# A change to a kernel

A Trainium2 kernel in Tile. Each change is traced through the code before it is run; then its result is given, and at the end why.

## The inputs

From the reference program:

~~~python
D_MODEL = 1024
BATCH = 1
SEQ = 256
DEPTH = 2
GRID_W = 64
HEAD_DIM = 64
A_Q_HEADS = 8
A_KV_HEADS = 2
ROPE_THETA = 10000.0
Q_BLOCK = 128
B_HEADS = 4
WIN_R = 8
WIN_C = 16
C_HEADS = 4
CONV_K = 5
GDN_CHUNK = 64
N_EXPERTS = 32
N_GROUPS = 8
TOP_K = 2
D_EXPERT = 512
DN_ALPHA = (2 * DEPTH) ** 0.25
DN_BETA = (8 * DEPTH) ** -0.25
A_Q_W = A_Q_HEADS * HEAD_DIM
A_KV_W = A_KV_HEADS * HEAD_DIM
B_W = B_HEADS * HEAD_DIM
C_W = C_HEADS * HEAD_DIM
IN_SPLITS = (A_Q_W, A_KV_W, A_KV_W,
             B_W, B_W, B_W,
             C_W, C_W, C_W, C_W,
             C_HEADS, C_HEADS, C_HEADS, C_HEADS,
             3 * D_MODEL)
IN_VALUE_BLOCKS = (2, 5, 8)
D_IN = sum(IN_SPLITS)
kernel_name = "hybrid_gqa_natten_gdn_moe_deepnorm"
F32 = jnp.float32
_drawn_inputs = setup_inputs
def setup_inputs(seed: int = 0) -> dict:
    key = jax.random.key(seed)
    ks = jax.random.split(key, 32)
    D = D_MODEL
    def nrm(k, shape, scale):
        return jax.random.normal(k, shape, F32) * scale
    col_scale = jnp.concatenate([
        jnp.full((n,), DN_BETA if i in IN_VALUE_BLOCKS else 1.0, F32)
        for i, n in enumerate(IN_SPLITS)]) * (D ** -0.5)
    dt = jnp.exp(jax.random.uniform(ks[8], (DEPTH, 2, C_HEADS), F32, math.log(1e-3), math.log(1e-1)))
    return {
        "x": nrm(ks[0], (BATCH, SEQ, D), 1.0),
        "ln0_g": 1.0 + nrm(ks[1], (D,), 0.01),
        "ln0_b": nrm(ks[2], (D,), 0.01),
        "w_in": jax.random.normal(ks[3], (DEPTH, D, D_IN), F32) * col_scale,
        "q_norm_g": 1.0 + nrm(ks[4], (DEPTH, HEAD_DIM), 0.01),
        "k_norm_g": 1.0 + nrm(ks[5], (DEPTH, HEAD_DIM), 0.01),
        "na_rpb": nrm(ks[6], (DEPTH, B_HEADS, 2 * WIN_R - 1, 2 * WIN_C - 1), 0.02),
        "conv_w": nrm(ks[7], (DEPTH, CONV_K, 3 * C_W), CONV_K ** -0.5),
        "A_log": jnp.log(jax.random.uniform(ks[9], (DEPTH, 2, C_HEADS), F32, 1.0, 16.0)),
        "dt_bias": dt + jnp.log(-jnp.expm1(-dt)),
        "gdn_norm_g": 1.0 + nrm(ks[10], (DEPTH, HEAD_DIM), 0.01),
        "w_branch_a": nrm(ks[11], (DEPTH, A_Q_W, D), A_Q_W ** -0.5),
        "w_branch_b": nrm(ks[12], (DEPTH, B_W, D), B_W ** -0.5),
        "w_branch_c": nrm(ks[13], (DEPTH, C_W, D), C_W ** -0.5),
        "w_out": nrm(ks[14], (DEPTH, D, D), DN_BETA * D ** -0.5),
        "ln1_g": 1.0 + nrm(ks[15], (DEPTH, D), 0.01),
        "ln1_b": nrm(ks[16], (DEPTH, D), 0.01),
        "w_router": nrm(ks[17], (D, N_EXPERTS), D ** -0.5),
        "router_bias": nrm(ks[18], (N_EXPERTS,), 0.01),
        "w1": nrm(ks[19], (DEPTH, N_EXPERTS, D, D_EXPERT), D ** -0.5),
        "w3": nrm(ks[20], (DEPTH, N_EXPERTS, D, D_EXPERT), DN_BETA * D ** -0.5),
        "w2": nrm(ks[21], (DEPTH, N_EXPERTS, D_EXPERT, D), DN_BETA * D_EXPERT ** -0.5),
        "ln2_g": 1.0 + nrm(ks[22], (DEPTH, D), 0.01),
        "ln2_b": nrm(ks[23], (DEPTH, D), 0.01),
    }
def setup_inputs(seed=0):
    import zlib
    import numpy as np
    out = dict(_drawn_inputs(seed))
    spreads = {}
    factors = {'ln0_g': 3.529,
     'ln0_b': 3.622,
     'q_norm_g': 8.0,
     'k_norm_g': 8.0,
     'na_rpb': 21.942,
     'gdn_norm_g': 8.0,
     'w_branch_a': 3.1,
     'ln1_g': 3.003,
     'ln1_b': 2.896,
     'ln2_g': 3.489,
     'ln2_b': 3.156}
    for name, (base, spread) in spreads.items():
        noise = np.random.default_rng([zlib.crc32(name.encode()), seed]).standard_normal(out[name].shape)
        drawn = base * np.exp(spread * noise) if base else spread * noise
        out[name] = __import__('jax').numpy.asarray(drawn.astype(out[name].dtype))
    for name, factor in factors.items():
        out[name] = (out[name] * factor).astype(out[name].dtype)
    return out
~~~

## The kernel

This version passes the check below. Parts that the changes do not touch are left out, as marked.

~~~python
import math
from contextlib import ExitStack, contextmanager
import numpy as np
import concourse.bass as bass
import concourse.tile as tile
from concourse import mybir
from concourse._compat import with_exitstack
F32 = mybir.dt.float32
F32R = mybir.dt.float32r
BF16 = mybir.dt.bfloat16
I32 = mybir.dt.int32
AF = mybir.ActivationFunctionType
OP = mybir.AluOpType
AX = mybir.AxisListType
PSUM = bass.MemoryType.PSUM
DRAM = bass.MemoryType.DRAM
D = 1024
S = 256
DEPTH = 2
NE = 32
NG = 8
F = 512
DIN = 5648
ALPHA = (2 * DEPTH) ** 0.25
NR = 15
NL = 7
NW = 4
NU = 4
AHEAD = 5
SPLIT = 3
EVERY = 12, 2
FREED = 1
PRI = 1000
SPRI = 400
XFREE = 'bqk'
RSPAWN, RLAG = "gc0", 7.52
POOL = (1, 2, 5, 13, 14, 15, 17, 18, 21, 23, 50, 62)
LAGS = {
# ... lines 39 to 44 left out
ORDER = ("ga0", "cqk", "cz", "cv", "akv", "aq", "ga1", "bqk", "bv", "gb0", "gb1", "gc0", "gc1")
CAP = 64
BIG = 1e30
TINY = 2.0 ** -126
CONST = {}
def _tie(n):
    i = np.arange(n)
    return np.where(i[None, :] < i[:, None], 0.0, TINY).reshape(1, n * n)
# ... lines 53 to 85 left out
    cols, at = [], 0
# ... lines 87 to 92 left out
_CONSTS = _consts()
KEPT = CONST["l2f"][0]
def bcast(ap, n=128):
    return bass.AP(tensor=ap.tensor, offset=ap.offset, ap=[[0, n]] + [list(x) for x in ap.ap])
@with_exitstack
def kernel_body(ctx: ExitStack, tc: tile.TileContext, a: dict, out: bass.AP):
    nc = tc.nc
    V, G, A, T, SP = nc.vector, nc.gpsimd, nc.scalar, nc.tensor, nc.sync
    cp = ctx.enter_context(tc.tile_pool(name="cp", bufs=1))
    ps = ctx.enter_context(tc.tile_pool(name="ps", bufs=1, space=PSUM))
    dr = ctx.enter_context(tc.tile_pool(name="dr", bufs=2, space=DRAM))
    scope, stacks = {}, {}
    def open_pool(side, name):
        if side in stacks:
            stacks.pop(side).close()
        stacks[side] = ExitStack()
        scope[side] = stacks[side].enter_context(
            tc.tile_pool(name=name + side[0], bufs=1, side=side, reuse_waits="tile"))
    @ctx.callback
    def close_pools():
        for side in ("right", "left"):
            stacks.pop(side).close()
    def pinned():
        return tc.manual_schedule(engines={mybir.EngineType.PE})
    def st(shape, tag, name, bufs=1, dt=F32, side="left"):
        return scope[side].tile(list(shape), dt, tag=tag, name=name, bufs=bufs)
    PLACES = {"X": {}, "B": {"big8": 1024, "cy1": 512, "cs0": 512}, "A": {"qTA": 1024, "gcs": 512, "cy0": 512},
# ... lines 120 to 128 left out
    BANKS = {"acc": 3, "one": 1, "s": 4}
    def bank(tag, name, shape=(128, 512)):
        return ps.tile(list(shape), F32, tag=tag, name=name, bufs=BANKS[tag])
    def tt(eng, o, x, y, op):
        return eng.tensor_tensor(out=o, in0=x, in1=y, op=op).ins
    def ts(eng, o, x, s1, op0, s2=None, op1=None):
        if op1 is None:
            eng.tensor_scalar(out=o, in0=x, scalar1=s1, scalar2=None, op0=op0)
        else:
            eng.tensor_scalar(out=o, in0=x, scalar1=s1, scalar2=s2, op0=op0, op1=op1)
    def stt(o, x, s, y, op0, op1):
        return V.scalar_tensor_tensor(out=o, in0=x, scalar=s, in1=y, op0=op0, op1=op1)
    clock = [0.0]
    def mm(o, l, r, start, stop):
        ins = T.matmul(o, l, r, start=start, stop=stop, skip_group_check=True).ins
        n = int(np.prod(r.shape[1:])) * (4 if r.dtype == F32 else 1)
        clock[0] += (0.66 if l.shape[-1] < 128 and n < 1024 else 1.0) * (n / 2400 + 0.015)
        return ins
    def tp(o, i):
        T.transpose(o, i, ident)
        clock[0] += 0.22
    def split(hi, lo, src, eng=V):
        return A.copy(hi, src).ins, eng.tensor_tensor(out=lo, in0=src, in1=hi.bitcast(F32), op=OP.subtract).ins
    def mm3(o, l, r, start, stop):
        (lh, ll), (rh, rl) = l, r
        mm(o, lh, rh, start, False)
        mm(o, lh, rl, False, False)
        mm(o, ll, rh, False, stop)
    cst = cp.tile([128, KEPT], F32, name="cst")
    def C(n):
        at, k = CONST[n]
        return cst[:, at:at + k] if at < KEPT else scope["cst"][:, at - KEPT:at - KEPT + k]
    def new_unit(x, name):
        return st((128, 1024), x, f"{x}_{name}", NW if x == "w" else NU, dt=F32 if x == "w" else F32R)
# ... lines 163 to 177 left out
    mhalf = cp.tile([128, 16], F32, name="mhalf")
    before, ones = (cp.tile([128, 128], BF16, name=n) for n in ("before", "ones"))
    rbias = cp.tile([128, NE], F32, name="rbias")
    h = cp.tile([128, 2, D], F32, name="h")
    hv = h.rearrange("p t (q k) -> p t k q", k=8)
    def rsqrt(o, x, scale, eps, n):
        with tc.high_priority(offset=PRI):
            ts(V, o, x, scale, OP.mult, eps, OP.add)
            return G.tensor_tensor(out=o, in0=o, in1=mhalf[:, :n], op=OP.pow)
    def bn(t, j, src=None):
        return V.bn_stats(out=scope["stats"][t][:, 6 * j:6 * j + 6],
                          in_=src[j] if src else h[:, t, j * 512:(j + 1) * 512]).ins
    def statistics(t, src=None, eps=1e-5, first=0):
        bs, mv = scope["stats"][t][:, :12], scope["stats"][t][:, 12:16]
        for j in range(first, 2):
            bn(t, j, src)
        V.bn_aggr(out=mv[:, 0:2], in_=bs)
        scope["rsqrt"] = rsqrt(mv[:, 2:3], mv[:, 1:2], 1.0, eps, 1)
        return mv
    def layernorm(t, gg, gb, src=None, eps=1e-5):
        normalise(t, gg, gb, statistics(t, src, eps), src)
    def centred(t, n, gg, mv, src=None):
        hs = h[:, t, n * 512:(n + 1) * 512]
        stt(hs, src[n] if src else hs, mv[:, 0:1], gg[:, n * 512:(n + 1) * 512], OP.subtract, OP.mult)
    def shifted(t, n, gb, mv):
        hs = h[:, t, n * 512:(n + 1) * 512]
        scope["normalised"] = stt(hs, hs, mv[:, 2:3], gb[:, n * 512:(n + 1) * 512], OP.mult, OP.add).ins
    def normalise(t, gg, gb, mv, src=None):
        for n in range(2):
            centred(t, n, gg, mv, src)
        for n in range(2):
            shifted(t, n, gb, mv)
    def stream(srcs, first, beside):
        loaded, ready = [], []
        def load():
            src, name = srcs[len(loaded)]
            k, n = src.shape[1:]
            w = (first.pop("w", None) or new_unit("w", name))[:, :k * n].rearrange("p (k f) -> p k f", k=k)
            SP.dma_start(w, src)
            loaded.append(w)
            beside(len(loaded))
        def cut():
            i = len(ready)
            w, name = loaded[i], srcs[i][1]
            k, n = w.shape[1:]
            u = [(first.pop(x, None) or new_unit(x, name))[:, :k * n].rearrange("p (k f) -> p k f", k=k)
                 for x in ("uh", "ul")]
            with tc.high_priority(offset=SPRI) if i >= SPLIT else ExitStack():
                made = split(u[0], u[1], w, G if i in POOL else V)
            ready.append(u)
            return made
        at = [0]
        def take():
            i = at[0]
            at[0] += 1
            for _ in range(2):
                while len(loaded) < min(len(srcs), i + AHEAD, len(ready) + NW):
                    load()
                while len(ready) < min(len(loaded), i + SPLIT):
                    cut()
            return ready[i]
# ... lines 239 to 241 left out
    def mixer(l, fetch, norm):
        gap, mix, gc, ym, units = scope["mixer"]
        sides, done = [], set()
        def spawn(name, gen, lag=0.0):
            sides.append([clock[0] + lag, name, gen, 0])
        def step(x):
            try:
                lag = next(x[2])
            except StopIteration:
                sides.remove(x)
                done.add(x[1])
                return
            if lag is None:
                lag = LAGS[x[1]][x[3]]
                x[3] += 1
            x[0] = clock[0] + lag
        def pump():
            for x in list(sides):
                if x[0] <= clock[0]:
                    step(x)
        def wait(name):
            while name not in done:
                x = min(sides, key=lambda x: x[0])
                clock[0] = max(clock[0], x[0])
                step(x)
        wi = a["w_in"][l]
        srcs = []
        def want(name, c0, w):
            for u in range(4):
                srcs.append((wi[256 * u:256 * u + 256, c0:c0 + w].rearrange("(k p) f -> p k f", p=128),
                             f"{name}{l}{u}"))
        COLS = {"cqk": (1536, 512), "cz": (2304, 272), "cv": (2048, 256), "akv": (512, 256), "aq": (0, 512),
# ... lines 274 to 279 left out
        NK = {"a": 4, "b": 2, "c": 2}
# ... lines 281 to 291 left out
        at = 0
# ... lines 293 to 306 left out
        def of(n, *shape):
            names = "abcd"[:len(shape)]
            w = where[n][:, :int(np.prod(shape))]
            if len(shape) == 1:
                return w
            return w.rearrange(f"p ({' '.join(names)}) -> p {' '.join(names)}", **dict(zip(names, shape)))
        def free(*gs):
            freed.update(gs)
            fetch_freed(FREED)
        def fetch_freed(n=NR):
            while n and places and places[0] in freed:
                places.pop(0)
                fetch()
                n -= 1
        take, cut = stream(srcs, units, lambda i: fetch_freed(int(len(srcs) - i >= EVERY[0] or i % EVERY[1] == 0)))
        def turn_in(t):
            ts_ = slice(t * 128, (t + 1) * 128)
            for j in range(2):
                b = bank("s", f"tp{l}{t}{j}")
                for k in range(4):
                    tp(b[:, k * 128:(k + 1) * 128], h[:, t, (4 * j + k) * 128:(4 * j + k + 1) * 128])
                bv = b.rearrange("p (k s) -> p k s", k=4)
                scope["turned"] = split(th[:, 4 * j:4 * j + 4, ts_], tl[:, 4 * j:4 * j + 4, ts_], bv)
# ... lines 330 to 344 left out
        def act(k, t=None):
            s = slice(0, S) if t is None else slice(t * 128, (t + 1) * 128)
            return th[:, k, s], tl[:, k, s]
        x8 = lambda ap: ap.rearrange("p (x d) -> p x d", d=64)
        first = scope["rsqrt"].ins
        cw, al, gn, wr = of("cw", 6, 5), of("al", 2, 8), of("gn", 3, 64), of("wr", 8, NE)
# ... lines 351 to 425 left out
        def chan(bs, uh, ul, u, k, m0, n):
            for m in range(n):
                c = slice((m0 + m) * 128, (m0 + m + 1) * 128)
                mm3(bs[m // 2][:, (m % 2) * S:(m % 2 + 1) * S], (uh[:, k, c], ul[:, k, c]),
                    act(2 * u + k), u == 0 and k == 0 and m % 2 == 0, u == 3 and k == 1)
# ... lines 431 to 475 left out
        def key_line(bs):
            for t in range(2):
                A.copy(vA[:, t], bs[t][:, 128:256])
                norm_rope(bs[t][:, :128], t, 2, 1, kA[:, t, :, 0], f"k{l}{t}")
                A.copy(kA[:, t, :, 1], kA[:, t, :, 0])
            yield
            b = bank("s", f"kTA{l}")
            for g_ in range(2):
                for t in range(2):
                    tp(b[:, g_ * 256 + t * 128:g_ * 256 + (t + 1) * 128], kA[:, t, g_].rearrange("p a d -> p (a d)"))
            A.copy(kT.rearrange("p g s -> p (g s)"), b)
# ... lines 487 to 499 left out
        def delta_line(vbank, zb):
# ... lines 501 to 516 left out
            def dh(ap8):
                return ap8.rearrange("p (d h) -> p d h", d=2)[:, :, None, :].to_broadcast([128, 2, 2, 4])
# ... lines 519 to 538 left out
            E = [E01[:, 0], E01[:, 1], E2m[:, 0]]
# ... lines 540 to 565 left out
            for i, (d, tri, lc) in enumerate(((0, "trif", "l2f"), (0, "strf", "l3f"), (1, "trib", "l2b"))):
                R = Rs[i]
# ... lines 568 to 630 left out
            Z = of("big7", 2, 8, 64)
# ... lines 632 to 655 left out
            d1 = dr.tile([16, 128, 16], F32, tag="d1", name=f"d1{l}")
# ... lines 657 to 671 left out
            d2 = dr.tile([2, 16, 128, 16], F32, tag="d2", name=f"d2{l}")
# ... lines 673 to 677 left out
            X = of("big5", 16, 64)
            Y = of("big6", 16, 64)
# ... lines 680 to 686 left out
            def mats(o, lt, rt):
                for x in range(8):
                    for c2 in range(2):
                        p0 = c2 * 64
                        mm(o[p0:p0 + 64, x * 64:x * 64 + 64], lt[p0:p0 + 64, x], rt[p0:p0 + 64, x], True, True)
# ... lines 692 to 734 left out
            def omm(l_, r_, t, c2, col, w):
                mm(ob[c2 * 64:c2 * 64 + 64, t * 256 + col:t * 256 + col + w], l_, r_, c2 not in started, True)
                started.add(c2)
# ... lines 738 to 815 left out
        def scores(heads, name):
            bs = [bank("s", f"s_{name}{hp}") for hp in range(2)]
            for t in range(2):
                for b, (q, k, _) in zip(bs, heads):
                    mm(b[:, t * 256:(t + 1) * 256], q[:, t * 128:(t + 1) * 128], k, True, True)
            return bs
# ... lines 822 to 836 left out
        def turn(pr, name):
            b = bank("s", f"pT_{name}")
            for kt in range(2):
                for t in range(2):
                    tp(b[:, kt * 256 + t * 128:kt * 256 + (t + 1) * 128], pr[:, t, kt * 128:(kt + 1) * 128])
            A.copy(pr.rearrange("p k s -> p (k s)"), b)
            return pr
        def values(br, m, pTs, vs):
            b = bank("s", f"o_{br}{l}{m}")
            for kt in range(2):
                for hp in range(2):
                    mm(b[hp * 64:hp * 64 + 64, :256], vs[hp][:, kt], pTs[hp][:, kt], kt == 0, kt == 1)
            split(yT[br][0][:, m], yT[br][1][:, m], b[:, :256])
# ... lines 850 to 867 left out
        def pair_a(m):
            g_ = m // 2
            return ([(qTA[p:p + 64, m], kT[p:p + 64, g_], None) for p in (0, 64)],
                    [vA[:, :, g_ * 64:g_ * 64 + 64]] * 2)
        bqk, vB = of("qA", 2, 2, S), of("kA", 2, 256)
        def pair_b(m):
            ub = of("ub", 2, 6, 64)
            with tc.issue_after(first):
                G.dma_start(ub, a["rpb"][l][:, 2 * m:2 * m + 2])
            def bias(i):
                return lambda t: ub[:, i, 2 - 2 * t:6 - 2 * t].rearrange("p a b -> p (a b)")
            return ([(bqk[p:p + 64, 0, m], bqk[p:p + 64, 1, m], bias(i)) for i, p in enumerate((0, 64))],
                    [vB[:, :, (2 * m + i) * 64:(2 * m + i) * 64 + 64] for i in range(2)])
        def attention_line():
            while not {"key", "query"} <= done:
                yield 1.0
            yield from attention("a", [lambda m=m: pair_a(m) for m in range(4)])
            while "b" not in done:
                yield 1.24
            yield from attention("b", [lambda m=m: pair_b(m) for m in range(2)])
            free("H")
        gth = {("a", n): mix[:, :, n * 512:(n + 1) * 512] for n in range(2)}
        def projections():
            for i, n in enumerate(ORDER):
# ... lines 892 to 895 left out
                if n == "cqk":
# ... lines 897 to 903 left out
                    conv(1, bs[1])
                elif n == "cz":
                    zb = [bank("acc", f"cz{l}{t}") for t in range(2)]
                    for u in range(4):
                        uh, ul = take()
                        for k in range(2):
                            for t in range(2):
                                mm3(zb[t][:, :272], act(2 * u + k, t), (uh[:, k], ul[:, k]),
                                    u == 0 and k == 0, u == 3 and k == 1)
                            yield
                elif n == "cv":
                    vbank = bank("acc", f"cv{l}")
                    for u in range(4):
# ... lines 917 to 920 left out
                    spawn("delta", delta_line(vbank, zb))
                elif n == "akv":
                    spawn("key", key_line((yield from token_major(n, 256))))
                elif n == "aq":
                    spawn("query", query_line((yield from token_major(n, 512))))
                elif n == "bqk":
                    bs = [bank("acc", f"bqk{l}{i}") for i in range(2)]
                    for u in range(4):
# ... lines 929 to 932 left out
                    for i in range(2):
                        A.copy(bqk[:, i].rearrange("p m s -> p (m s)"), bs[i])
                elif n == "bv":
                    bs = yield from token_major(n, 256)
                    for t in range(2):
# ... lines 938 to 949 left out
        def merge(br):
            nk = NK[br]
            w = 1024 // nk
            for u in range(nk):
                uh, ul = take()
                for t in range(2):
# ... lines 956 to 963 left out
                    if br != "a":
                        tt(G if br == "b" or t else V, mix[:, t, sl], mix[:, t, sl], x, OP.add)
                    if br == "c" and u == 1 and t == 0:
                        turn_mix(0)
                    yield
        def turn_mix(half):
            for k in (4 * half, 4 * half + 2):
                b = bank("s", f"tpm{l}{k}")
                for j in range(2):
                    for t in range(2):
                        tp(b[:, j * 256 + t * 128:j * 256 + (t + 1) * 128], mix[:, t, (k + j) * 128:(k + j + 1) * 128])
                bv = b.rearrange("p (k s) -> p k s", k=2)
                m = slice(k % 4, k % 4 + 2)
                A.mul(mh[half][:, m], bv, 0.5)
                stt(ml[half][:, m], bv, 0.5, mh[half][:, m].bitcast(F32), OP.mult, OP.subtract)
        def project():
            bs = [[bank("one" if t and n else "acc", f"wo{l}{t}{n}") for n in range(2)] for t in range(2)]
            def products(us, u, n, t):
                for k in range(2):
                    kk = 2 * u + k
                    tok = slice(t * 128, (t + 1) * 128)
                    mm3(bs[t][n], (mh[u // 2][:, kk % 4, tok], ml[u // 2][:, kk % 4, tok]), (us[0][:, k], us[1][:, k]), kk == 0, kk == 7)
            for u in range(2):
                for n in range(2):
                    us = take()
                    for t in range(2):
                        products(us, u, n, t)
                        yield
                    if u == 0 and n == 0:
                        turn_mix(1)
                        for i, name in enumerate(("ln1_g", "ln1_b")):
# ... lines 995 to 997 left out
            lgs = []
            fold = gap[:, :NE]
            V.tensor_reduce(out=fold, in_=ident.rearrange("p (j e) -> p e j", e=NE), axis=AX.X, op=OP.add)
            def residual(t, n):
                hs = h[:, t, n * 512:(n + 1) * 512]
                stt(hs, hs, ALPHA, bs[t][n], OP.mult, OP.add)
            def turn_out(t, j):
                b = bank("s", f"hx{l}{t}{j}")
                for k in range(4):
                    tp(b[:, k * 128:(k + 1) * 128], h[:, t, (4 * j + k) * 128:(4 * j + k + 1) * 128])
                A.copy(hx[:, t, 4 * j:4 * j + 4], b.rearrange("p (k s) -> p k s", k=4))
            def logits(t, j):
                if j == 0:
                    lgs.append(bank("s", f"lt{l}{t}"))
                for i in range(4):
                    mm(lgs[t][i * NE:(i + 1) * NE, :128], gwr[:, 4 * j + i], hx[:, t, 4 * j + i], j == 0, j == 1)
            def scaled(t, mv):
                part = gap[:, 64 + t * 128:192 + t * 128]
                copied = A.copy(part, lgs[t][:, :128]).ins
                lgs[t] = bank("s", f"lg{l}{t}")[:, :NE]
                scope["chosen"] = mm(lgs[t], part, fold, True, True)
                stt(lgs[t], lgs[t], mv[:, 2:3], bwr, OP.mult, OP.add)
                A.activation(lgs[t], lgs[t], AF.Exp, scale=-1.0)
                return copied
# ... lines 1022 to 1055 left out
            for i, op in ((0, OP.mult), (1, OP.add)):
                tt(G, hs, hs, mix[:, i, 512:], op)
            scope["logits"] = lgs
        spawn("attention", attention_line())
        for _ in projections():
# ... lines 1061 to 1065 left out
            if br == "c":
                wait("delta")
            for _ in merge(br):
                pump()
        for _ in project():
            pass
        fetch_freed()
    def fetcher(l):
        todo = []
        for e in range(NE + 1):
            if e < NE:
                for i in range(2):
                    for n in ("w1", "w3"):
                        todo.append((a[n][l][e].rearrange("(p k) f -> p k f", k=8)[:, 4 * i:4 * i + 4], f"{n}{l}{e}{i}"))
            if e:
                for i in range(2):
                    todo.append((a["w2"][l][e - 1][256 * i:256 * i + 256].rearrange("(p k) f -> p k f", k=2),
                                 f"w2{l}{e - 1}{i}"))
        got, at, lefts = [], [0], {}
        def left(j):
            return st((128, 2048), f"wl{j}", f"wl{l}{j}{len(got)}")
        def fetch(limit=NR):
            i = len(got)
            if i < min(limit, len(todo)):
                src, name = todo[i]
                right = i % (NR + NL) < NR
                j = i % (NR + NL) - NR
                w = st((128, 2048), "wr", name, NR, side="right") if right else lefts.pop(j, None) or left(j)
                w = w.rearrange("p (k f) -> p k f", k=src.shape[1])
                for k in [slice(0, None)] if i + 1 < len(todo) else [slice(0, 1), slice(1, 2)]:
                    SP.dma_start(w[:, k], src[:, k])
                got.append(w)
        def slab():
            at[0] += 1
            while len(got) < at[0]:
                fetch(at[0])
            return got[at[0] - 1]
        return fetch, slab, lambda js: lefts.update((j, left(j)) for j in js)
    def moe(l, fetch, slab, reserve):
        P, W, X, PT, ops, hid, hidT = {}, {}, {}, {}, {}, {}, {}
        new = {"P": lambda q: st((128, 2, 4, 64), "P", f"P{l}{q}", dt=F32R),
               "W": lambda p: st((128, 2, 2, 64), "W", f"W{l}{p}", 2),
               "PT": lambda p: st((128, 256), "PT", f"PT{l}{p}", dt=F32R),
               "hid": lambda e: st((128, 256), "hid", f"hid{l}{e}"),
               "hidT": lambda e: st((128, 2, 128), "hidT", f"hidT{l}{e}")}
        X[2] = st((128, 8, 2, 64), "xg", f"xg{l}2")
        W[0], W[1], P[0], PT[0] = (new[n](p) for n, p in (("W", 0), ("W", 1), ("P", 0), ("PT", 0)))
        rt = st((128, 288), "rt", f"rt{l}")
        scratch = st((128, 2048), "op", f"rs{l}")
        hid[0], hidT[0] = (new[n](0) for n in ("hid", "hidT"))
        fl = st((128, 1), "fl", f"fl{l}", dt=I32)
        reserve((1, 0, 2, 3))
        hs = [st((128, 2, 8, 128), n, f"{n}{l}", dt=F32R) for n in ("hh", "hl")]
        reserve((4, 5, 6))
        for _ in range(NL):
            fetch(NR + NL)
        def transpose_h(hx, t, name):
            for j in range(2):
                b = bank("s", f"{name}{t}{j}")
                for k in range(4):
                    for i in range(2):
                        mm(b[:, k * 128:(k + 1) * 128], hs[i][:, t, 4 * j + k].bitcast(F32), ident, i == 0, i == 1)
                A.copy(hx[:, 4 * j:4 * j + 4], b.rearrange("p (k s) -> p k s", k=4))
        pin = pinned()
        pin.__enter__()
        yb = [[bank("one" if t and n else "acc", f"my{l}{t}{n}") for n in range(2)] for t in range(2)]
        def start(t, n):
            mm(yb[t][n], ident, h[:, t, n * 512:(n + 1) * 512], True, False)
        with tc.issue_after(scope["chosen"]):
            start(0, 0)
            start(0, 1)
            start(1, 0)
            start(1, 1)
        for j in range(2):
            for t in range(2):
                k = slice(4 * j, 4 * j + 4)
                split(hs[0][:, t, k], hs[1][:, t, k], hv[:, t, k], G)
        comb, pos = (rt[:, 64 * i:64 * i + 64].rearrange("p (t e) -> p t e", t=2) for i in range(2))
        s, sel, loss = (scratch[:, 64 * i:64 * i + 64].rearrange("p (t e) -> p t e", t=2) for i in range(3))
        both = scratch[:, 192:224].bitcast(BF16).rearrange("p (t e) -> p t e", t=2)
        d4 = scratch[:, 256:512].rearrange("p (g i j) -> p g i j", i=4, j=4)
        d8 = scratch[:, 512:640].rearrange("p (t i j) -> p t i j", i=8, j=8)
        sm = rt[:, 128:].rearrange("p (a b) -> p a b", a=10)
        hi, lo = (sm[:, 2 * i:2 * i + 2].rearrange("p a b -> p (a b)").rearrange("p (x c) -> p x c", c=2)
                  for i in range(2))
        m1, ml, gs, ge = (sm[:, 4 + i] for i in range(4))
        r2 = sm[:, 8]
        slotw = r2[:, 12:14]
        for t in range(2):
            ts(V, s[:, t], scope["logits"][t], 1.0, OP.add)
        V.reciprocal(s, s)
        tt(V, sel, s, rbias[:, None, :].to_broadcast([128, 2, NE]), OP.add)
        gv = sel.rearrange("p t (g c) -> p (t g) c", c=4)
        pairs = lambda ap, n: (ap[:, :, None, :].to_broadcast([128, ap.shape[1], n, n]),
                               ap[:, :, :, None].to_broadcast([128, ap.shape[1], n, n]))
        tie = lambda d, n: C("tie").rearrange("p (i j) -> p i j", j=8)[:, None, :n, :n].to_broadcast([128, d.shape[1], n, n])
        tt(V, hi, gv[:, :, 0::2], gv[:, :, 1::2], OP.max)
        tt(V, lo, gv[:, :, 0::2], gv[:, :, 1::2], OP.add)
        tt(V, m1, hi[:, :, 0], hi[:, :, 1], OP.add)
        tt(V, ml, lo[:, :, 0], lo[:, :, 1], OP.max)
        tt(V, gs, m1, ml, OP.max)
        tt(V, d4, *pairs(gv, 4), OP.subtract)
        tt(V, d8, *pairs(gs.rearrange("p (t g) -> p t g", t=2), 8), OP.subtract)
        beaten = tt(V, d8, d8, tie(d8, 8), OP.is_ge)
        V.tensor_reduce(out=ge.rearrange("p (t g) -> p t g", t=2), in_=d8, axis=AX.X, op=OP.max)
        with tc.issue_after(beaten):
            tt(V, d4, d4, tie(d4, 4), OP.is_ge)
        V.tensor_reduce(out=loss.rearrange("p t (g c) -> p (t g) c", c=4), in_=d4, axis=AX.X, op=OP.add)
        stt(both.rearrange("p t (g c) -> p (t g) c", c=4), loss.rearrange("p t (g c) -> p (t g) c", c=4), 1.5,
            ge[:, :, None].to_broadcast([128, 16, 4]), OP.is_lt, OP.is_gt)
        b = bank("s", f"rk{l}")
        mm(b[:, 0:32], before, both[:, 0], True, True)
        mm(b[:, 32:64], ones, both[:, 0], True, False)
        mm(b[:, 32:64], before, both[:, 1], False, True)
        mm(b[:, 64:96], ones, both[:, 0], True, False)
        ranked = mm(b[:, 64:96], ones, both[:, 1], False, True)
        rkv = b[:, 0:64].rearrange("p (t e) -> p t e", t=2)
        stt(pos, rkv, 1.0, both, OP.add, OP.mult)
        pin.__exit__(None, None, None)
        def general():
            flag = nc.values_load(fl[0:1, 0:1], min_val=0, max_val=S)
            with tc.If(flag > CAP):
                hy = st((128, 8, 128), "xg", f"hy{l}")
                w = st((128, 2, 256), "P", f"ow{l}")
                u = st((128, 256), "hid", f"ou{l}")
                over = sm[:, 9, 0:1]
                with tc.For_i(0, NE) as e:
                    def part(n, i):
                        view = "o (k p) f -> p (o k) f" if n == "w2" else "o (p k) f -> p (o k) f"
                        src = a[n][l][bass.ds(e, 1)].rearrange(view, p=128)
                        per = src.shape[2] // 256
                        G.dma_start(w[:, i % 2], src[:, i // per, i % per * 256:i % per * 256 + 256])
                        return w[:, i % 2]
                    for t in range(2):
                        stt(over, pos[:, t, bass.ds(e, 1)], CAP + 0.5, comb[:, t, bass.ds(e, 1)], OP.is_gt, OP.mult)
                        transpose_h(hy, t, f"hy{l}")
                        b1, b3 = (bank("s", f"o{i}{l}{t}") for i in (1, 3))
                        for b, n in ((b1, "w1"), (b3, "w3")):
                            for i in range(16):
                                mm(b[:, i % 2 * 256:i % 2 * 256 + 256], hy[:, i // 2], part(n, i), i == 0, i > 13)
                        for half in range(2):
                            f = slice(half * 256, half * 256 + 256)
                            A.activation(u, b1[:, f], AF.Tanh, scale=0.5)
                            stt(u, u, 1.0, b1[:, f], OP.add, OP.mult)
                            stt(u, u, over, b3[:, f], OP.mult, OP.mult)
                            bt = bank("s", f"ot{l}{t}{half}")
                            for k in range(2):
                                tp(bt[:, k * 128:(k + 1) * 128], u[:, k * 128:(k + 1) * 128])
                            A.copy(u, bt[:, :256])
                            for i in range(8):
                                k, n = i // 4, i % 4
                                mm(yb[t][n // 2][:, n % 2 * 256:n % 2 * 256 + 256], u[:, k * 128:(k + 1) * 128],
                                   part("w2", 8 * half + i), False, False)
        def select(q):
            P[q] = P.get(q) or new["P"](q)
            for t in range(2):
                tt(V, P[q][:, t], pos[:, t, 4 * q:4 * q + 4][:, :, None].to_broadcast([128, 4, 64]),
                   C("slot")[:, None, :].to_broadcast([128, 4, 64]), OP.is_equal)
        def weigh(p):
            W[p] = W.get(p) or new["W"](p)
            for t in range(2):
                tt(G, W[p][:, t], P[p // 2][:, t, p % 2 * 2:p % 2 * 2 + 2].bitcast(F32),
                   comb[:, t, 2 * p:2 * p + 2][:, :, None].to_broadcast([128, 2, 64]), OP.mult)
        def place(p):
            if p % 3 < 2:
                return h[:, p % 3].rearrange("p (k e s) -> p k e s", k=8, e=2)
            return st((128, 8, 2, 64), "xg", f"xg{l}{p}")
        def gather(q, k0):
            for p in (2 * q, 2 * q + 1):
                X[p] = X.get(p) or place(p)
            b = bank("s", f"xg{l}{q}{k0}")
            for k in range(2):
                for i in range(2):
                    for t in range(2):
                        mm(b[:, k * 256:(k + 1) * 256], hs[i][:, t, k0 + k], P[q][:, t].rearrange("p e s -> p (e s)"),
                           k == 0 and t == 0 and i == 0, k == 1 and t == 1 and i == 1)
            bv = b.rearrange("p (k x e s) -> p k x e s", k=2, x=2, e=2)
            for x in range(2):
                (A.copy if x else V.tensor_copy)(X[2 * q + x][:, k0:k0 + 2], bv[:, :, x])
        def transpose_P(p):
            b = bank("s", f"PT{l}{p}")
            for t in range(2):
                tp(b[:, t * 128:(t + 1) * 128], W[p][:, t].rearrange("p e s -> p (e s)"))
            PT[p] = PT.get(p) or new["PT"](p)
            V.tensor_reduce(out=slotw[:, p % 2:p % 2 + 1], in_=b[:, :256], axis=AX.X, op=OP.max)
            ts(V, PT[p], b[:, :256], 0.0, OP.is_gt)
        def up(e):
            b = bank("s", f"h13{l}{e}")
            for half in range(2):
                if e == 0 and half:
                    gather(0, 4)
                    gather(0, 6)
                for i in range(2):
                    w = slab()
                    for k in range(4):
                        for hf in range(2):
                            mm(b[hf * 64:hf * 64 + 64, i * 256:(i + 1) * 256],
                               X[e // 2][:, 4 * half + k, e % 2], w[:, k, hf * 256:(hf + 1) * 256],
                               k == 0 and half == 0 and i == 0, k == 3 and half == 1)
            u = hid[e] = hid.get(e) or new["hid"](e)
            A.activation(u, b[:, :256], AF.Tanh, scale=0.5)
            stt(u, u, 1.0, b[:, :256], OP.add, OP.mult)
            scope["last"] = [tt(V, u, u, b[:, 256:], OP.mult)]
        def transpose_hid(e):
            b = bank("s", f"hT{l}{e}")
            for j in range(2):
                tp(b[:, j * 128:(j + 1) * 128], hid[e][:, j::2])
            hidT[e] = hidT.get(e) or new["hidT"](e)
            scope["last"].append(A.copy(hidT[e].rearrange("p j s -> p (j s)"), b[:, :256]).ins)
        def down(e):
            bs = [bank("s", f"mo{l}{e}{n}") for n in range(1 + (e == NE - 1))]
            bs = [bs[0], bs[-1]]
            for hf in range(2):
                w2 = slab()
                for j in range(2):
                    for n in range(2):
                        mm(bs[n][n * 64:n * 64 + 64], hidT[e][:, j, hf * 64:hf * 64 + 64],
                           w2[:, j, n * 512:(n + 1) * 512], hf == 0 and j == 0, hf == 1 and j == 1)
            p = e // 2
            if e % 2 == 0:
                ops[p] = st((128, 2, 1024), "op", f"op{l}{p}", dt=F32R)
            q = slice(e % 2 * 64, e % 2 * 64 + 64)
            w = slotw[q, p % 2:p % 2 + 1]
            for n in range(2):
                src, (hi, lo) = bs[n][n * 64:n * 64 + 64], (ops[p][q, i, n * 512:(n + 1) * 512] for i in range(2))
                A.activation(hi, src, AF.Copy, scale=w)
                stt(lo, src, w, hi.bitcast(F32), OP.mult, OP.subtract)
        def combine(p):
            for t in range(2):
                for n in range(2):
                    for i in range(2):
                        mm(yb[t][n], PT[p][:, t * 128:(t + 1) * 128], ops[p][:, i, n * 512:(n + 1) * 512],
                           False, i == 1 and p == NE // 2 - 1)
        def expert_step(e):
            q = e // 4 + 1
            more = e < NE and q < NE // 4
            if e < NE:
                if more and e % 4 == 1:
                    select(q)
                if e % 2 == 0 and e:
                    weigh(e // 2)
                up(e)
            if e:
                down(e - 1)
            if more and e % 4 > 1:
                for k0 in (0, 2):
                    gather(q, e % 4 // 3 * 4 + k0)
            if e < NE:
                transpose_hid(e)
            if e and e % 2 == 0:
                combine(e // 2 - 1)
                if e < NE:
                    transpose_P(e // 2)
        with pinned():
            select(0)
            tt(V, comb, s, both, OP.mult)
            V.tensor_reduce(out=r2[:, 8:10], in_=comb, axis=AX.X, op=OP.add)
            V.reciprocal(r2[:, 8:10], r2[:, 8:10])
            tt(V, comb, comb, r2[:, 8:10][:, :, None].to_broadcast([128, 2, NE]), OP.mult)
            ts(V, comb, comb, 0.5 / ALPHA, OP.mult)
            weigh(0)
            V.tensor_reduce(out=r2[:, 10:11], in_=b[:, 64:96], axis=AX.X, op=OP.max)
            V.tensor_copy(fl, r2[:, 10:11])
            gather(0, 0)
            gather(0, 2)
            transpose_P(0)
            for e in range(12):
                expert_step(e)
        general()
        with pinned():
            for e in range(12, NE + 1):
                expert_step(e)
        scope["stats"] = [sm[:, t] for t in range(2)]
        def norm(t, gains):
            layernorm(t, *gains, yb[t], 1e-5 / ALPHA ** 2)
        return norm
    SP.dma_start(h[:, 0], a["x"][0][0:128])
    G.memset(mhalf, -0.5)
    open_pool("right", "w")
    norm = lambda t, gains: layernorm(t, *gains)
    for l in range(DEPTH):
        gains = open_mixer(l)
# ... lines 1348 to 1353 left out
        else:
            SP.dma_start(gains[0], bcast(a["ln2_g"][l - 1]))
            SP.dma_start(gains[1], bcast(a["ln2_b"][l - 1]))
        fetch, slab, reserve = fetcher(l)
        with pinned():
            mixer(l, fetch, lambda t: norm(t, gains))
        open_pool("left", f"e{l}")
        norm = moe(l, fetch, slab, reserve)
    gains = st((128, 2, D), "hh", f"gains{l}")
    gains = [gains[:, 0], gains[:, 1]]
    G.dma_start(gains[0], bcast(a["ln2_g"][l]))
# ... lines 1365 to 1368 left out
_OUTS = [((1, 256, 1024), "float32")]
def _bias_layout(rpb):
# ... lines 1371 to 1374 left out
    dc = np.clip(k[None, :] - q[:, None] + 15, 0, 30)
    got = np.full((DEPTH, 2, 64, 4, 6, 64), -BIG, np.float32)
    for j in range(2):
        for m in range(6):
            dr_ = m + 1 - 3 - j + 7
            for hh in range(4):
                got[:, j, :, hh, m] = np.where(inside[None], rpb[:, hh, dr_][:, dc], np.float32(-BIG))
    return got.reshape(DEPTH, 128, 4, 6, 64)
def kernel(**inputs):
    import concourse.bacc as _bacc
    import concourse.tile as _tile
    from concourse.bass_utils import run_bass_kernel_spmd as _run
    ins = {n: np.ascontiguousarray(v) for n, v in inputs.items()}
    ins["rpb"] = _bias_layout(ins.pop("na_rpb"))
    ins["conv_w"] = np.ascontiguousarray(
        ins["conv_w"].reshape(DEPTH, 5, 6, 128).transpose(0, 3, 2, 1))
# ... lines 1391 to 1393 left out
    for n, v in ins.items():
        arrays[f"in_{n}_dram"] = v
        aps[n] = nc.dram_tensor(f"in_{n}_dram", v.shape, mybir.dt.from_np(v.dtype), kind="ExternalInput").ap()
    (shape, dtype), = _OUTS
    out = nc.dram_tensor("out_0_dram", shape, mybir.dt.from_np(np.dtype(dtype)), kind="ExternalOutput").ap()
# ... lines 1399 to 1403 left out
~~~

## The check

Each version is built for the chip and then run in the instruction-level simulator with its race detector on. The run must end, and the outputs must be finite and agree with the reference within bounds. A version can fail by a data race, a semaphore race, a deadlock, NaN or inf, wrong values, a read of memory that it has not written, or a refusal by the build. The simulator fills memory that was never written with NaN and refuses most reads of bytes that still belong to an earlier tile. Tile gives a tile its slot at its first write; tiles of one tag take their slots in the order in which the code first writes them, while other ready work may be reordered; a deadlock over slots is found when the kernel is built.

## Change 1, to the kernel above

~~~diff
--- before.py
+++ after.py
@@ -1081,44 +1081,52 @@
                 for i in range(2):
                     todo.append((a["w2"][l][e - 1][256 * i:256 * i + 256].rearrange("(p k) f -> p k f", k=2),
                                  f"w2{l}{e - 1}{i}"))
+        todo.insert(NR, todo.pop(0))
         got, at, lefts = [], [0], {}
         def left(j):
-            return st((128, 2048), f"wl{j}", f"wl{l}{j}{len(got)}")
+            return st((128, 2048), j if j == "op" else f"wl{j}", f"wl{l}{j}{len(got)}")
         def fetch(limit=NR):
             i = len(got)
             if i < min(limit, len(todo)):
                 src, name = todo[i]
-                right = i % (NR + NL) < NR
-                j = i % (NR + NL) - NR
-                w = st((128, 2048), "wr", name, NR, side="right") if right else lefts.pop(j, None) or left(j)
+                j = (i if i < NR else i - 1) % (NR + NL) - NR
+                if i == NR:
+                    w = lefts.pop("op", None) or left("op")
+                elif j < 0:
+                    w = st((128, 2048), "wr", name, NR, side="right")
+                else:
+                    w = lefts.pop(j, None) or left(j)
                 w = w.rearrange("p (k f) -> p k f", k=src.shape[1])
                 for k in [slice(0, None)] if i + 1 < len(todo) else [slice(0, 1), slice(1, 2)]:
                     SP.dma_start(w[:, k], src[:, k])
                 got.append(w)
         def slab():
+            i = at[0]
             at[0] += 1
-            while len(got) < at[0]:
-                fetch(at[0])
-            return got[at[0] - 1]
+            while len(got) <= max(i, NR):
+                fetch(i + 1)
+            return got[NR if i == 0 else i - 1 if i <= NR else i]
         return fetch, slab, lambda js: lefts.update((j, left(j)) for j in js)
     def moe(l, fetch, slab, reserve):
         P, W, X, PT, ops, hid, hidT = {}, {}, {}, {}, {}, {}, {}
         new = {"P": lambda q: st((128, 2, 4, 64), "P", f"P{l}{q}", dt=F32R),
-               "W": lambda p: st((128, 2, 2, 64), "W", f"W{l}{p}", 2),
+               "W": lambda p: st((128, 2, 2, 64), "W", f"W{l}{p}"),
                "PT": lambda p: st((128, 256), "PT", f"PT{l}{p}", dt=F32R),
                "hid": lambda e: st((128, 256), "hid", f"hid{l}{e}"),
                "hidT": lambda e: st((128, 2, 128), "hidT", f"hidT{l}{e}")}
         X[2] = st((128, 8, 2, 64), "xg", f"xg{l}2")
-        W[0], W[1], P[0], PT[0] = (new[n](p) for n, p in (("W", 0), ("W", 1), ("P", 0), ("PT", 0)))
+        W[0], PT[0], P[0] = (new[n](0) for n in ("W", "PT", "P"))
+        part_h = lambda n: st((128, 2, 8, 128), n, f"{n}{l}", dt=F32R)
+        hs = [part_h("hh")]
         rt = st((128, 288), "rt", f"rt{l}")
-        scratch = st((128, 2048), "op", f"rs{l}")
-        hid[0], hidT[0] = (new[n](0) for n in ("hid", "hidT"))
+        scratch = [st((128, n), x, f"rs{x}{l}") for x, n in (("hid", 256), ("hidT", 256), ("sc", 128))]
         fl = st((128, 1), "fl", f"fl{l}", dt=I32)
-        reserve((1, 0, 2, 3))
-        hs = [st((128, 2, 8, 128), n, f"{n}{l}", dt=F32R) for n in ("hh", "hl")]
-        reserve((4, 5, 6))
-        for _ in range(NL):
-            fetch(NR + NL)
+        scope["pad"] = st((128, 128), "pad", f"pad{l}")
+        reserve(("op", 0, 1, 2))
+        hs.append(part_h("hl"))
+        reserve((3, 4, 5, 6))
+        for _ in range(NL + 1):
+            fetch(NR + NL + 1)
         def transpose_h(hx, t, name):
             for j in range(2):
                 b = bank("s", f"{name}{t}{j}")
@@ -1141,10 +1149,10 @@
                 k = slice(4 * j, 4 * j + 4)
                 split(hs[0][:, t, k], hs[1][:, t, k], hv[:, t, k], G)
         comb, pos = (rt[:, 64 * i:64 * i + 64].rearrange("p (t e) -> p t e", t=2) for i in range(2))
-        s, sel, loss = (scratch[:, 64 * i:64 * i + 64].rearrange("p (t e) -> p t e", t=2) for i in range(3))
-        both = scratch[:, 192:224].bitcast(BF16).rearrange("p (t e) -> p t e", t=2)
-        d4 = scratch[:, 256:512].rearrange("p (g i j) -> p g i j", i=4, j=4)
-        d8 = scratch[:, 512:640].rearrange("p (t i j) -> p t i j", i=8, j=8)
+        s, sel, loss = (scratch[0][:, 64 * i:64 * i + 64].rearrange("p (t e) -> p t e", t=2) for i in range(3))
+        both = scratch[0][:, 192:224].bitcast(BF16).rearrange("p (t e) -> p t e", t=2)
+        d4 = scratch[1].rearrange("p (g i j) -> p g i j", i=4, j=4)
+        d8 = scratch[2].rearrange("p (t i j) -> p t i j", i=8, j=8)
         sm = rt[:, 128:].rearrange("p (a b) -> p a b", a=10)
         hi, lo = (sm[:, 2 * i:2 * i + 2].rearrange("p a b -> p (a b)").rearrange("p (x c) -> p x c", c=2)
                   for i in range(2))
@@ -1305,6 +1313,9 @@
                 if e % 2 == 0 and e:
                     weigh(e // 2)
                 up(e)
+            if e % 2 and e > 1:
+                combine((e - 3) // 2)
+                transpose_P(e // 2)
             if e:
                 down(e - 1)
             if more and e % 4 > 1:
@@ -1312,10 +1323,8 @@
                     gather(q, e % 4 // 3 * 4 + k0)
             if e < NE:
                 transpose_hid(e)
-            if e and e % 2 == 0:
+            if e == NE:
                 combine(e // 2 - 1)
-                if e < NE:
-                    transpose_P(e // 2)
         with pinned():
             select(0)
             tt(V, comb, s, both, OP.mult)
~~~

### Trace

1. Hunks, in order.
   - `fetcher`: `todo.insert(NR, todo.pop(0))` moves load 0 to position 15. `left("op")` uses tag `op`; slot arithmetic in `fetch` and indexing in `slab` change.
   - `moe` setup: tag `W` goes from 2 bufs to 1. `W[1]`, `hid[0]` and `hidT[0]` are no longer made up front. The `op` scratch becomes three tiles under `hid`, `hidT` and `sc`. An unused `pad` tile is added, `reserve` is reordered, and 8 fetches replace 7.
   - Router scratch views: `s`, `sel`, `loss`, `both`, `d4`, `d8` are rebased.
   - `expert_step`: `combine` and `transpose_P` move from the end of an even step to the middle of the next odd step, with a final `combine` at `e == NE`.

2. Does the load permutation still hand out the right slab? After the pop and insert, `got[0..14]` are old loads 1..15, `got[15]` is old load 0, and `got[i]` for i > 15 is old load i. `slab` returns `got[15]` for i=0, `got[i-1]` for 1..15 and `got[i]` afterwards: i=1 gives old 1, i=15 gives `got[14]` = old 15, and i=16 gives old 16. For i=191 the index is 191 of 192. All correct.

3. Do the slots agree? For i=0..14, `j` is negative, so tag `wr`. i=15 takes `op`. i=16..22 gives (15..21)%22-15 = 0..6, the left slots. i=23 gives 22%22-15 = -15, `wr` again. Can `slab` spin for ever on `fetch(i + 1)`? That needs `len(got)` at most 15 with `i + 1` no greater than it. The setup makes 8 fetches up to limit 23 after the mixer's loads, so 15 loads become 23. At i=23 `fetch(24)` makes progress.

4. Tag `op`, one slot: slab old 0 is written first and read in the first trip of `up(0)`. `ops[0]` is first written in `down(0)` at step 1. Both are 8192 bytes per partition, and the order is right.

5. Router scratch sizes: `s`, `sel`, `loss` take 192 words and `both` 32 more, inside 256. `d4` needs 16·4·4 = 256 and `d8` 2·8·8 = 128, which fit exactly. The last read of `scratch[0]` is `tt(V, comb, s, both, OP.mult)`, before `up(0)` writes `hid[0]`. `d4` is last read by the `loss` reduction, before `hidT[0]`. Each view is written before it is read.

6. Space: one `W` buffer (256 words) goes; `sc` (128) and `pad` (128) come. The net is zero words, so this hunk does not enlarge the pool by raw size.

7. Order of the moved combine. Step 3 runs `combine(0)`, `transpose_P(1)`, then `down(2)`. `ops[0]` was filled by `down(0)` and `down(1)` in steps 1 and 2, and `ops[1]` starts only in `down(2)`, after `combine(0)` in PE order. Step 31 runs `combine(14)`, `transpose_P(15)`, `down(30)`; step 32 runs `down(31)`, then `combine(15)`. `PT` is read before it is replaced. `slotw` for pair p is written at step 2p+1 before `down(2p)`. The numbers hold.

8. Tag `P` has one slot. `select(1)` writes `P[1]` at step 1, yet `weigh(1)`, written at step 2, reads `P[1//2]` = `P[0]`. So `weigh(1)` has to be scheduled ahead of `select(1)`. It runs on GpSimd, which is not pinned, so that is possible once `W[1]` has a slot. With one `W` slot that means after the transposes of `transpose_P(0)`, which precede step 0 on the PE. This instance closes.

9. In general, `P[q]` needs `weigh(2q-1)`, hence the release of `W[2q-2]`, hence `transpose_P(2q-2)` at step 4q-3. The first PE reader of `P[q]` is `gather(q, 0)` at step 4q-2. For q=2: `transpose_P(2)` at step 5, gather at step 6. Inside the loop the PE order has no cycle.

10. What happens at `general()`, between steps 11 and 12? It makes `w = st((128, 2, 256), "P", f"ow{l}")`, the next tile of tag `P` after `P[3]` (selected at step 9). `ow` is first written by `part`'s DMA inside the `If`. `P[3]` must first be released, so all its readers must be scheduled before the `If`: `gather(3, ...)` at steps 10 and 11, `weigh(6)` (written at step 12) and `weigh(7)` (written at step 14, reading `P[7 // 2]`).

11. Before the change, `W[7]` took the second slot and needed only `W[5]` released. `transpose_P(5)` ran at the end of step 10, so both weighs could move ahead of the `If`, and `ow` got its slot.

12. After the change, `W[6]` needs `transpose_P(5)`, now at step 11, still before the `If`. `W[7]` needs `W[6]` released, that is the transposes of `transpose_P(6)`. These now stand at step 13, and on the pinned PE they follow `combine(5)` of the same step.

13. Can that PE work move ahead of the `If`? `combine(5)` accumulates into `yb[t][n]`, and the `If` body also accumulates into `yb[t][n // 2]` and stands earlier in the code. So `combine(5)` depends on the `If`, and the `If` is scheduled as one unit. The chain is: `If` (`ow`) → release of `P[3]` → `weigh(7)` → slot of `W[7]` → release of `W[6]` → `transpose_P(6)` → `combine(5)` → `If`. It is a cycle.

14. Could the other tags of `general` matter instead? `hy` takes `xg` after `X[5]`, last read in `up(11)`; `ou` takes `hid` after `hid[11]`, read at step 11. Both are free. Runtime skipping of the branch does not help, because slots are assigned at build.

15. Weighing: loads, scratch and the combine order come out right. The single `W` slot together with the delayed `transpose_P` closes a slot cycle through `ow`, on every schedule that respects the pinned PE order and the `yb` dependency. The forecast is a slot deadlock found while building.

Verdict before the run: it deadlocks (chance of passing: 14 in 100).

### Result

The version deadlocked.

~~~text
DeadlockException: Deadlock detected!
Tile W07_4263 (needed by I-4264, InstTensorTensor from kernel.py::133) is waiting for a slot of tag 'W' of pool 'e0l' (bufs=1); all of that tag's slots are held by W06_4108.
Tile ow0_3826 (needed by I-3824, BassTileConditionalBlock from kernel.py::1195) is waiting for a slot of tag 'P' of pool 'e0l' (bufs=1); all of that tag's slots are held by P03_3528.
Tile w20140_4416 (needed by I-4417, InstDMACopy from kernel.py::1101) is waiting for a slot of tag 'wr' of pool 'wr' (bufs=15); all of that tag's slots are held by w10120_4112, w10121_4132, w10130_4182, w10131_4202, w10151_4377, w20110_4157, w20111_4163, w20120_4241, w20121_4247, w30120_4122, w30121_4142, w30130_4192, w30131_4212, w30150_4367, w30151_4387.
Tile wl00104_4593 (needed by I-4594, InstDMACopy from kernel.py::1101) is waiting for a slot of tag 'wl0' of pool 'e0l' (bufs=1); all of that tag's slots are held by wl0082_4267.
Tile wl01105_4599 (needed by I-4600, InstDMACopy from kernel.py::1101) is waiting for a slot of tag 'wl1' of pool 'e0l' (bufs=1); all of that tag's slots are held by wl0183_4277.
Tile wl02106_4619 (needed by I-4620, InstDMACopy from kernel.py::1101) is waiting for a slot of tag 'wl2' of pool 'e0l' (bufs=1); all of that tag's slots are held by wl0284_4287.
Tile wl03107_4629 (needed by I-4630, InstDMACopy from kernel.py::1101) is waiting for a slot of tag 'wl3' of pool 'e0l' (bufs=1); all of that tag's slots are held by wl0385_4297.
Tile wl04108_4639 (needed by I-4640, InstDMACopy from kernel.py::1101) is waiting for a slot of tag 'wl4' of pool 'e0l' (bufs=1); all of that tag's slots are held by wl0486_4312.
Tile wl05109_4649 (needed by I-4650, InstDMACopy from kernel.py::1101) is waiting for a slot of tag 'wl5' of pool 'e0l' (bufs=1); all of that tag's slots are held by wl0587_4318.
[cut]
~~~

## Trying a fix

Steps 12 and 13 already found this: W07_4263 waits for the one W slot of W06_4108, and ow0_3826 for P03_3528, which weigh(7) must still read. A repair needs a second place for odd W tiles; tag sc, enlarged over the unused pad, keeps the space total.

~~~diff
--- before.py
+++ after.py
@@ -1111,5 +1111,5 @@
         P, W, X, PT, ops, hid, hidT = {}, {}, {}, {}, {}, {}, {}
         new = {"P": lambda q: st((128, 2, 4, 64), "P", f"P{l}{q}", dt=F32R),
-               "W": lambda p: st((128, 2, 2, 64), "W", f"W{l}{p}"),
+               "W": lambda p: st((128, 2, 2, 64), "sc" if p % 2 else "W", f"W{l}{p}"),
                "PT": lambda p: st((128, 256), "PT", f"PT{l}{p}", dt=F32R),
                "hid": lambda e: st((128, 256), "hid", f"hid{l}{e}"),
@@ -1120,7 +1120,6 @@
         hs = [part_h("hh")]
         rt = st((128, 288), "rt", f"rt{l}")
-        scratch = [st((128, n), x, f"rs{x}{l}") for x, n in (("hid", 256), ("hidT", 256), ("sc", 128))]
+        scratch = [st((128, 256), x, f"rs{x}{l}") for x in ("hid", "hidT", "sc")]
         fl = st((128, 1), "fl", f"fl{l}", dt=I32)
-        scope["pad"] = st((128, 128), "pad", f"pad{l}")
         reserve(("op", 0, 1, 2))
         hs.append(part_h("hl"))
@@ -1153,5 +1152,5 @@
         both = scratch[0][:, 192:224].bitcast(BF16).rearrange("p (t e) -> p t e", t=2)
         d4 = scratch[1].rearrange("p (g i j) -> p g i j", i=4, j=4)
-        d8 = scratch[2].rearrange("p (t i j) -> p t i j", i=8, j=8)
+        d8 = scratch[2][:, :128].rearrange("p (t i j) -> p t i j", i=8, j=8)
         sm = rt[:, 128:].rearrange("p (a b) -> p a b", a=10)
         hi, lo = (sm[:, 2 * i:2 * i + 2].rearrange("p a b -> p (a b)").rearrange("p (x c) -> p x c", c=2)
~~~

W[7] now follows W[5], whose transposes stand at step 11, and W[6] follows W[4], read at step 9. Both weighs can precede the conditional, so P[3] is released for ow. W[1] waits only for d8, dead before the loop. Tag sc grows by 128 words and pad gives back 128, so later tags keep their places. The remaining risk is a fault elsewhere in the change, hidden by this deadlock. Chance of passing: 83 in 100.

The patched version passed the check.

The run confirms that the patched lines pass this check; the patched version was not run on a chip. The patch cures the fault and gives up the cut to one place for `W` tiles: even ones use `W`, odd ones `sc`. "A repair needs a second place for odd W tiles" is too strong: `ow` could leave tag `P` instead. "later tags keep their places" likely fails for `fl`, which stood between `sc` and `pad`.

## Why change 1 failed

The rule comes from the code and the message: a tile gets a slot only after every access to the previous holder, and a conditional block waits whole for the slot of a one-slot tag, such as `P`, whose tile is first written in it. What protected `general()` before was a second `W` tile, not the position of `transpose_P`. The edge back to the block is not named in the part shown; it is likely `yb`. The weight tiles listed are likely downstream.

On a chip. The build stops while the instructions are being ordered, so no program exists and nothing reaches a chip.

The trace in hindsight. The forecast was right, and for the real cause. Steps 10 to 13 decided it. The result settles the `P` and `W` waits; the `yb` edge stays likely.

Two general formulas miss their first case. Step 7, "`slotw` for pair p is written at step 2p+1", fails for p=0: `transpose_P(0)` stands before step 0, and `e > 1` excludes step 1. Step 9, "`transpose_P(2q-2)` at step 4q-3", fails for q=1 likewise; step 8 had it right. Neither touches the finding. Step 15 gives the delayed `transpose_P` a part in the cycle that it does not have: undelayed, `transpose_P(6)` would stand at the end of step 12, already behind `combine(5)` and after `general()`, so the single `W` slot closes the cycle without the delay. The patched version keeps the delay and passes.

Step 3's count of 15 loads after the mixer rests on left-out lines, those that fill `places`. No second fault was named, and the passing run showed none.

To carry over. When a tag's buffer count is cut or its last reader is moved later, trace the slot chain of every tile that a conditional block first writes: the remaining readers of the tile whose slot it takes must be able to run before the block, including those written after it in the code.
